# A change to a kernel

A Trainium2 kernel in Tile for eight cores. Each change is traced through the code before it is run; then its result is given, and at the end why.

## The inputs

From the reference program:

~~~python
D_MODEL = 1024
BATCH = 1
SEQ = 1024
DEPTH = 1
GRID_W = 64
CTX_LEN = 256
HEAD_DIM = 64
ATTN_HEADS = 8
ATTN_KV_HEADS = 2
GQA_GROUP = ATTN_HEADS // ATTN_KV_HEADS
RET_HEADS = 8
ATTN_WIDTH = ATTN_HEADS * HEAD_DIM
KV_WIDTH = ATTN_KV_HEADS * HEAD_DIM
RET_WIDTH = RET_HEADS * HEAD_DIM
MIX_WIDTH = ATTN_WIDTH + RET_WIDTH
IN_PROJ_WIDTH = ATTN_WIDTH + 2 * KV_WIDTH + 4 * RET_WIDTH
SPLITS = (ATTN_WIDTH, ATTN_WIDTH + KV_WIDTH, ATTN_WIDTH + 2 * KV_WIDTH,
          ATTN_WIDTH + 2 * KV_WIDTH + RET_WIDTH, ATTN_WIDTH + 2 * KV_WIDTH + 2 * RET_WIDTH,
          ATTN_WIDTH + 2 * KV_WIDTH + 3 * RET_WIDTH)
FFN_HIDDEN = -(-8 * D_MODEL // (3 * 256)) * 256
N_MOD = 6
QBLOCK = 128
RET_CHUNK = 128
ROPE_BASE = 10000.0
ATTN_SCALE = HEAD_DIM ** -0.5
EPS = 1e-6
kernel_name = 'hybrid_gqa_retention_dit_block'
_drawn_inputs = setup_float32
def setup_float32(seed: int = 0) -> dict:
    key = jax.random.key(0)
    ks = jax.random.split(key, 18)
    D = D_MODEL
    nrm = lambda k, shape: jax.random.normal(k, shape, jnp.float32)
    w = lambda k, shape, fan_in, g=1.0: nrm(k, shape) * (g * fan_in ** -0.5)
    gain = lambda k, shape: 1.0 + 0.05 * nrm(k, shape)
    gammas = 1.0 - 2.0 ** (-5.0 - jnp.arange(RET_HEADS, dtype=jnp.float32))
    base = jnp.log(-jnp.log(gammas))
    return {
        'x': nrm(ks[0], (BATCH, SEQ, D)),
        'c': nrm(ks[1], (BATCH, D)),
        'ctx': nrm(ks[2], (BATCH, CTX_LEN, D)),
        'c_ctx': nrm(ks[3], (D,)),
        'w_mod': w(ks[4], (DEPTH, D, N_MOD * D), D, 0.5),
        'b_mod': 0.02 * nrm(ks[5], (DEPTH, N_MOD * D)),
        'g_pre_mix': gain(ks[6], (DEPTH, D)),
        'g_post_mix': gain(ks[7], (DEPTH, D)),
        'g_pre_ffn': gain(ks[8], (DEPTH, D)),
        'g_post_ffn': gain(ks[9], (DEPTH, D)),
        'w_in': w(ks[10], (DEPTH, D, IN_PROJ_WIDTH), D),
        'q_norm_g': gain(ks[11], (DEPTH, HEAD_DIM)),
        'k_norm_g': gain(ks[12], (DEPTH, HEAD_DIM)),
        'ret_decay_fwd': base + 0.1 * nrm(ks[13], (DEPTH, RET_HEADS)),
        'ret_decay_bwd': base + 0.1 * nrm(ks[14], (DEPTH, RET_HEADS)),
        'w_out': w(ks[15], (DEPTH, MIX_WIDTH, D), MIX_WIDTH),
        'w_ffn_in': w(ks[16], (DEPTH, D, 2 * FFN_HIDDEN), D),
        'w_ffn_out': w(ks[17], (DEPTH, FFN_HIDDEN, D), FFN_HIDDEN),
    }
def setup_float32(seed=0):
    import zlib
    import numpy as np
    out = dict(_drawn_inputs(seed))
    spreads = {}
    factors = {'g_post_mix': 3.746,
     'g_pre_ffn': 2.991,
     'g_post_ffn': 3.8,
     'q_norm_g': 8.0,
     'k_norm_g': 8.0}
    for name, (base, spread) in spreads.items():
        noise = np.random.default_rng([zlib.crc32(name.encode()), seed]).standard_normal(out[name].shape)
        drawn = base * np.exp(spread * noise) if base else spread * noise
        out[name] = __import__('jax').numpy.asarray(drawn.astype(out[name].dtype))
    for name, factor in factors.items():
        out[name] = (out[name] * factor).astype(out[name].dtype)
    return out
def setup_inputs():
    return {k: jnp.asarray(v).astype(jnp.bfloat16) for k, v in setup_float32(0).items()}
~~~

## The kernel

This version passes the check below. Parts that the changes do not touch are left out, as marked.

~~~python
import numpy as np
import concourse.bass as bass
from concourse import mybir
from concourse.libnrt import PhysicalAddress, get_dma_mask_from_physical, logical_to_physical_core_id
BF = mybir.dt.bfloat16
H16 = mybir.dt.float16
F32 = mybir.dt.float32
ACT = mybir.ActivationFunctionType
OP = mybir.AluOpType
AX = mybir.AxisListType
ET = mybir.EngineType
EPS = 1e-6
D = 1024
HID = 2816
ALL = [list(range(8))]
DEPTH = 3
WBUFS = 17
def input_shard_spec():
    eight = ("core_a", "core_b", "hbm")
    return {
        "x": (None, eight, None),
        "c": (None, eight),
        "c_ctx": (eight,),
        "w_mod": (None, eight, None),
    }
def _tables():
# ... lines 27 to 35 left out
    posrow = np.concatenate([np.tile(p + 1, (64, 1)), np.tile(128 - p, (64, 1))], axis=0)
    posc = -np.stack([127 - p, p, 255 - p, 127 - p, p, 128 + p, p, p], axis=1)
    tab = np.concatenate([np.eye(128), np.maximum(i - j, 0), np.maximum(j - i, 0), posrow, posc], axis=1)
    return rope, tab.astype(ml_dtypes.bfloat16)
def kernel(tc, ins, outs):
    nc = tc.nc
    V, S, G, T = nc.vector, nc.scalar, nc.gpsimd, nc.tensor
# ... lines 43 to 51 left out
    ):
        n = [0]
        def sb(shape, dt, name, tag=None):
            return cp.tile(shape, dt, name=name, tag=tag or name)
        def tmp(shape, dt, tag, bufs=2):
            n[0] += 1
            return kp.tile(shape, dt, name=f"{tag}_{n[0]}", tag=tag, bufs=bufs)
        def psB(shape=(128, 512), dt=F32, hint="psB"):
            n[0] += 1
            return pp.tile(list(shape), dt, name=f"{hint}{n[0]}", tag="B", bufs=8)
        modr = sb([128, 8, 32], F32, "modr")
        modr2 = sb([128, 8, 32], F32, "modr2")
        KX = sb([65, 8, 256], H16, "KX")
        VX = sb([128, 8, 130], BF, "VX")
        KVr = sb([128, 8, 64], BF, "KVr")
        STr = sb([128, 8, 64], BF, "STr")
# ... lines 68 to 75 left out
        ):
            sems = list(cc.sems)
            def bcast(dst, src, repeat=None, rearrange=None):
                s = sems.pop(0)
                kw = dict(repeat=repeat) if repeat else dict(rearrange=rearrange)
                inc = cc.remote_dma_broadcast_einops(dst, src, remote_sem=s, **kw)
                cc.wait_inc(s, inc, acquire=[dst])
            issued = []
            def dep(d, on, why):
                tc.add_manual_dep(d.ins, on.ins.name, mybir.DependencyInfo(mybir.DependencyClass.Sync, mybir.DependencyReason.DATA), reason=why)
            def wload(dst, src, after=None):
                d = nc.sync.dma_start(out=dst, in_=src)
                if len(issued) >= DEPTH:
                    dep(d, issued[-DEPTH], "pace the weight stream")
                if after is not None:
                    dep(d, after, "behind an exchange")
                issued.append(d)
            def wtile():
                n[0] += 1
                return wp.tile([128, 2048], BF, name=f"w{n[0]}", tag="w")
            def wpiece(src, after=None):
                t = wtile()
                wload(t[:].rearrange("p (k n) -> p k n", k=src.shape[1]) if len(src.shape) == 3 else t[:], src, after)
                return t
            def wblock(src, c0, after=None):
                return [wpiece(src[:, 4 * h:4 * h + 4, c0:c0 + 512], after if h == 0 else None) for h in range(2)]
# ... lines 102 to 115 left out
            tab = sb([128, 520], BF, "tab")
            S.dma_start(out=tab[:], in_=tab_d[:, :])
            dec = sb([128, 18], BF, "dec")
# ... lines 119 to 122 left out
            ropet = sb([128, 128], F32, "ropet")
            G.dma_start(out=ropet[:], in_=rope_d[bass.ds(pid * 128, 128), :])
            G.dma_start(out=dec[:, 16:17], in_=ins["ret_decay_fwd"][0, bass.ds(pid, 1)].partition_broadcast(128))
            G.dma_start(out=dec[:, 17:18], in_=ins["ret_decay_bwd"][0, bass.ds(pid, 1)].partition_broadcast(128))
            KC = sb([65, 2, 256], H16, "KC")
            vpay = sb([128, 2, 65], BF, "vpay")
            VC = sb([128, 2, 2, 65], BF, "VC")
            V.memset(KX[64:65], 1.0)
            V.memset(KC[64:65], 1.0)
            V.memset(vpay[:, :, 64:65], 1.0)
            V.memset(VC[:, :, :, 64:65], 1.0)
            epst = sb([128, 1], F32, "epst")
# ... lines 135 to 137 left out
            ln8 = sb([128, 1], F32, "ln8")
            V.memset(ln8[:], float(np.log(0.125)))
            ident = tab[:, 0:128]
            identh = sb([128, 128], H16, "identh")
            def warm(ps, count):
                w = ps.shape[-1] if len(ps.shape) == 2 else None
                for _ in range(count):
                    T.matmul(ps[:, 0:512], ident, tab[:, 0:512], start=True, stop=True, skip_group_check=True)
            def rstd(ss, width):
                r = tmp([128, width], F32, f"rstd{width}", bufs=4)
                m = tmp([128, width], F32, f"ms{width}", bufs=4)
                S.activation(m[:], ss, ACT.Ln, bias=epst[:])
                S.activation(r[:], m[:], ACT.Exp, scale=-0.5)
                return r
            def sumsq(src, s):
                junk = tmp([128, D], BF, "junk", bufs=1)
                S.activation(junk[:, 0:src.shape[-1]], src, ACT.Square, scale=1.0 / 32, accum_out=s)
# ... lines 155 to 158 left out
            V.reciprocal(ce[:], ce[:])
            V.tensor_tensor(csil[:], ce[:], ccol[:], OP.mult)
            V.tensor_copy(identh[:], ident)
            psm = psB([128, 16, 2])
            for b in range(16):
                T.matmul(psm[:, b, :], wm1[:, b * 128:(b + 1) * 128], csil[:], start=(b == 0), stop=True, skip_group_check=True)
            mod1 = sb([128, 32], F32, "mod1")
# ... lines 166 to 170 left out
            nc.sync.dma_start(out=gqk[:, 64:128], in_=ins["k_norm_g"][0].partition_broadcast(128))
            nc.sync.dma_start(out=gqk[:, 0:64], in_=ins["q_norm_g"][0].partition_broadcast(128))
            w_qa = wblock(win, 0)
            ct = sb([128, 2, D], BF, "ct", tag="s4a")
            wload(ct[:], ins["ctx"][0].rearrange("(t p) d -> p t d", p=128))
            def xhat(src):
                s = tmp([128, 1], F32, "ss", bufs=4)
                sumsq(src, s[:])
                r = rstd(s[:], 1)
                xh = tmp([128, D], H16, "xh", bufs=3)
                V.tensor_scalar(xh[:], src, r[:], None, OP.mult)
                return xh
            def transposes(xh):
                pt = psB([128, 8, 128], H16)
                for k in range(8):
                    T.transpose(pt[:, k, :], xh[:, k * 128:(k + 1) * 128], identh[:])
                return pt
            chT = sb([128, 8, 2, 128], H16, "chT")
            xh = xhat(xt[:])
            vT = sb([128, 80], F32, "vT")
            ptv = psB([128, 80], BF)
            T.transpose(ptv[:], vecs[0:80, :], tab[0:80, 0:80])
            S.activation(vT[:], ptv[:], ACT.Copy)
            ptx = [psB([128, 4, 128], H16) for _ in range(2)]
            for k in range(8):
                T.transpose(ptx[k // 4][:, k % 4, :], xh[:, k * 128:(k + 1) * 128], identh[:])
            m1 = sb([128, 2, 8, 2], F32, "m1")
# ... lines 198 to 200 left out
            Am = sb([128, 8, 2], F32, "Am")
            V.scalar_tensor_tensor(Am[:], m1[:, 1], 1.0, vT[:, 48:56].unsqueeze(2).to_broadcast([128, 8, 2]), OP.add, OP.mult)
            hT = sb([128, 8, 128], H16, "hT", tag="s2b")
            hcT = sb([128, 8, 256], H16, "hcT", tag="s4c")
            for k in range(8):
                if k < 4:
                    V.tensor_scalar(hT[:, k, :], ptx[0][:, k, :], Am[:, k, 0:1], m1[:, 0, k, 0:1], OP.mult, OP.add)
                else:
                    S.activation(hT[:, k, :], ptx[1][:, k - 4, :], ACT.Identity, scale=Am[:, k, 0:1], bias=m1[:, 0, k, 0:1])
            lg = sb([128, 18], F32, "lg")
            S.activation(lg[:, 0:16], dec[:, 0:16], ACT.Exp)
            lgcol = sb([128, 8], F32, "lgcol")
            A1 = sb([128, 8, 128], F32, "A1", tag="s4b")
            A2 = sb([128, 8, 128], F32, "A2", tag="s4a")
            D1 = sb([128, 8, 128], F32, "D1", tag="hid")
            b3 = lambda ap, m: ap.unsqueeze(m).to_broadcast([128, 8, 128])
            G.tensor_copy(lgcol[0:64, :], lg[0:64, 0:8])
            G.tensor_copy(lgcol[64:128, :], lg[64:128, 8:16])
            G.tensor_tensor(A1[:], b3(tab[:, 128:256], 1), b3(lg[:, 0:8], 2), OP.mult)
            Cq, Sq, Ck, Sk = (sb([128, 64], H16, f"rt{i}") for i in range(4))
            def rope_tab(Ct, St, o):
                V.tensor_tensor(Ct[:], ropet[:, 0:64], gqk[:, o:o + 64], OP.mult)
                V.tensor_tensor(St[:, 0:32], ropet[:, 64:96], gqk[:, o + 32:o + 64], OP.mult)
                V.tensor_tensor(St[:, 32:64], ropet[:, 96:128], gqk[:, o:o + 32], OP.mult)
            crs = []
            def ctx_stat(t):
                s = tmp([128, 1], F32, "ss", bufs=4)
                sumsq(ct[:, t, :], s[:])
                crs.append(rstd(s[:], 1))
            def ctx_hat(t):
                xh = tmp([128, D], H16, "xh", bufs=3)
                V.tensor_scalar(xh[:], ct[:, t, :], crs[t][:], None, OP.mult)
                ch.append(xh)
# ... lines 234 to 236 left out
            rope_tab(Cq, Sq, 0)
            gkh = sb([128, 64], H16, "gkh")
            G.tensor_copy(gkh[:], gqk[:, 64:128])
            posc = sb([128, 8], F32, "posc")
            G.tensor_copy(posc[:], tab[:, 512:520])
            ropeb = sb([128, 2, 128], BF, "ropeb")
            G.tensor_copy(ropeb[:, 0, :], ropet[:])
            G.tensor_scalar(ropeb[:, 1, :], ropet[:], 0.125, None, OP.mult)
            def proj(w, ncol, lhs=None, pre=0):
                ps = psB([128, 512], hint="proj")
                warm(ps, pre)
                for k in range(8):
                    if len(w) == 2:
                        r = w[k // 4][:, (k % 4) * 512:(k % 4) * 512 + 512]
                    else:
                        r = w[0][:, k * 256:(k + 1) * 256]
                    T.matmul(ps[:, 0:ncol], hT[:, k, :] if lhs is None else lhs(k), r, start=(k == 0), stop=(k == 7))
                return ps
            def heads(ap):
                return ap.rearrange("p (h e) -> p h e", e=64)
            def squares(ps, H):
                sq = tmp([128, H, 64], F32, f"sq{H}", bufs=1 if H > 2 else 3)
                S.activation(sq[:], ps, ACT.Square, scale=0.125)
                return sq
            def head_ss(sq, H):
                ss = tmp([128, H], F32, f"ssh{H}", bufs=4)
                V.tensor_reduce(ss[:], sq[:], AX.X, OP.add)
                return ss
            def rope(dst, src, Ct, St, H, dt, tag, E=V):
                t1 = tmp([128, H, 64], dt, f"{tag}1", bufs=1)
                t2 = tmp([128, H, 64], dt, f"{tag}2", bufs=1)
                E.tensor_tensor(t1[:], src, Ct.unsqueeze(1).to_broadcast([128, H, 64]), OP.mult)
                for h in range(2):
                    E.tensor_tensor(t2[:, :, 32 * h:32 * h + 32], src[:, :, 32 - 32 * h:64 - 32 * h],
                                    St[:, 32 * h:32 * h + 32].unsqueeze(1).to_broadcast([128, H, 32]), OP.mult)
                E.tensor_tensor(dst, t1[:], t2[:], OP.add)
# ... lines 273 to 280 left out
            rope(krope[:], kraw[:], Ck[:], Sk[:], 2, H16, "rk")
            kn = tmp([128, 2, 64], H16, "kn")
            g_k = V.tensor_tensor(kn[:], krope[:], r[:].unsqueeze(2).to_broadcast([128, 2, 64]), OP.mult)
            pq = proj(w_qa, 512)
            sqq = squares(heads(pq[:]), 8)
            qraw = tmp([128, 8, 64], H16, "qraw", bufs=1)
            S.activation(qraw[:], heads(pq[:]), ACT.Copy)
# ... lines 288 to 291 left out
            V.tensor_copy(kpay[:], pt[:].rearrange("p a b -> p (a b)"))
            bcast(KX[0:64], kpay[:], repeat="R p f -> S p R f")
            bcast(VX[:], vpay[:].rearrange("p a b -> p (a b)"), repeat="R p f -> S p R f")
            w_kr = wblock(win, 1280)
            w_vr = wblock(win, 1792, g_k)
            w_own = sb([128, 8, 128], BF, "w_own")
            G.dma_start(out=w_own[:, :, 0:64], in_=win[:, :, bass.ds(pid * 64 + 1280, 64)])
            G.dma_start(out=w_own[:, :, 64:128], in_=win[:, :, bass.ds(pid * 64 + 1792, 64)])
            G.tensor_tensor(A2[:], b3(tab[:, 256:384], 1), b3(lg[:, 8:16], 2), OP.mult)
            G.tensor_tensor(A1[:], A1[:], A2[:], OP.add)
            G.tensor_tensor(D1[:], b3(tab[:, 384:512], 1), b3(lgcol[:], 2), OP.mult)
            w_gr = wblock(win, 2304)
            w_qr = wblock(win, 768)
            wm2 = [wpiece(wmod[:, 2048 * (1 + i):2048 * (2 + i)]) for i in range(2)]
            w_o = [wblock(wo, 512 * b) for b in range(2)]
            ssq = head_ss(sqq, 8)
            rq = rstd(ssq[:], 8)
            for t in range(2):
                ctx_stat(t)
            qrope = tmp([128, 8, 64], H16, "qrope", bufs=1)
            rope(qrope[:], qraw[:], Cq[:], Sq[:], 8, H16, "rq")
            qn = tmp([128, 8, 64], H16, "qn", bufs=1)
            V.tensor_tensor(qn[:], qrope[:], rq[:].unsqueeze(2).to_broadcast([128, 8, 64]), OP.mult)
            def context_h(ks, E):
                for k in ks:
                    src = chT[:, k].rearrange("p t q -> p (t q)")
                    if E is S:
                        S.activation(hcT[:, k, :], src, ACT.Identity, scale=Am[:, k, 1:2], bias=m1[:, 0, k, 1:2])
                    else:
                        E.tensor_scalar(hcT[:, k, :], src, Am[:, k, 1:2], m1[:, 0, k, 1:2], OP.mult, OP.add)
            dcT = sb([128, 8, 128], BF, "dcT")
            mask = sb([128, 8, 128], BF, "mask")
            def spin(count):
                warm(psB(hint="wm"), count)
            krr = sb([128, 8, 64], BF, "krr")
            kd = sb([128, 8, 2, 64], BF, "kd", tag="s2c")
            wk = sb([128, 8, 2], F32, "wk")
            vr = sb([128, 8, 64], BF, "vr")
            krw = tmp([128, 8, 64], BF, "krw", bufs=1)
            def ret_k():
                pkr = proj(w_kr, 512)
                S.activation(krw[:], heads(pkr[:]), ACT.Copy)
                rope(krr[:], krw[:], ropeb[:, 1, 0:64], ropeb[:, 1, 64:128], 8, BF, "rr", E=G)
                for d in range(2):
                    S.activation(wk[:, :, d], lg[:, 8 * d:8 * d + 8], ACT.Exp, scale=posc[:, d:d + 1])
                for d in range(2):
                    G.tensor_tensor(kd[:, :, d, :], krr[:], wk[:, :, d:d + 1].to_broadcast([128, 8, 64]), OP.mult)
            vrw = tmp([128, 8, 64], BF, "vrw", bufs=1)
            vsum = tmp([128, 8], F32, "vsum", bufs=1)
            QT = sb([65, 8, 128], H16, "QT")
            for hf in range(2):
                pt = psB([64, 4, 128], H16)
                for h in range(4):
                    T.transpose(pt[:, h, :], qn[:, 4 * hf + h, :], identh[:])
                if hf == 0:
                    V.tensor_copy(QT[0:64, 0:4], pt[:])
                else:
                    S.activation(QT[0:64, 4:8], pt[:], ACT.Copy)
            for t in range(2):
                ctx_hat(t)
            def ctx_T(t):
                ptc = transposes(ch[t])
                S.activation(chT[:, :, t, :], ptc[:], ACT.Copy)
            E1 = tmp([128, 8, 128], BF, "xh", bufs=3)
            def masks():
                S.activation(E1[:], A1[:], ACT.Exp, scale=-1.0)
                S.activation(dcT[:], D1[:], ACT.Exp, scale=-1.0)
                G.tensor_tensor(mask[:], E1[:], ident.unsqueeze(1).to_broadcast([128, 8, 128]), OP.add)
            def ret_v():
                pvr = proj(w_vr, 512)
                S.activation(vrw[:], heads(pvr[:]), ACT.Copy)
            def ret_vc():
                V.tensor_reduce(vsum[:], vrw[:], AX.X, OP.add)
                V.tensor_scalar(vsum[:], vsum[:], 1.0 / 64, None, OP.mult)
                G.tensor_tensor(vr[:], vrw[:], vsum[:].unsqueeze(2).to_broadcast([128, 8, 64]), OP.subtract)
# ... lines 367 to 369 left out
            def score_x(h, bs=(0, 1)):
                for b in bs:
                    ps = psB(hint="S")
                    T.matmul(ps[:], QT[0:64, h, :], KXv[0:64, 4 * b:4 * b + 4, h // 4, :], start=True, stop=True)
                    V.tensor_reduce(mx3[:, h, b:b + 1], ps[:], AX.X, OP.max)
            def score_c(h2):
                ps = psB([128, 2, 256], hint="SC")
                for u in range(2):
                    h = 2 * h2 + u
                    T.matmul(ps[:, u, :], QT[0:64, h, :], KC[0:64, h // 4, :], start=(u == 0), stop=True, skip_group_check=True)
                V.tensor_reduce(mx3[:, 2 * h2:2 * h2 + 2, 2], ps[:], AX.X, OP.max)
            def row_max(kv):
                hs = slice(4 * kv, 4 * kv + 4)
                mm = tmp([128, 4], F32, "mm")
                V.tensor_reduce(mm[:], mx3[:, hs, :], AX.X, OP.max)
                V.tensor_scalar(mxn[:, hs], mm[:], -1.0, None, OP.mult)
            def max_row(kv):
                hs = slice(4 * kv, 4 * kv + 4)
                pm = psB([128, 4, 128], hint="pm")
                for u in range(4):
                    T.matmul(pm[64:65, u, :], mxn[:, 4 * kv + u:4 * kv + u + 1], identh[:], start=(u == 0), stop=True, skip_group_check=True)
                S.activation(QT[64:65, hs, :], pm[64:65], ACT.Copy)
            mixT = sb([128, 8, 128], BF, "mixT")
            att = sb([128, 8, 64], BF, "att")
            def attend(kv, fill):
                hs = slice(4 * kv, 4 * kv + 4)
                po = psB([128, 4, 65], hint="po")
                pts = {}
                for kt in range(12):
                    if kt < 10:
                        ps = psB([128, 512], hint="ST")
                        kl = KC[:, kv, kt * 128:(kt + 1) * 128] if kt < 2 else KXv[:, kt - 2, kv, :]
                        T.matmul(ps[:], kl, QT[:, hs, :], start=True, stop=True)
                        PT = tmp([128, 4, 128], BF, "PT", bufs=4)
                        S.activation(PT[:], ps[:].rearrange("p (h q) -> p h q", h=4), ACT.Exp)
                        pts[kt] = PT
                    for f in fill.get(kt, ()):
                        f()
                    if kt > 1:
                        j = kt - 2
                        vv = VC[:, j, kv, :] if j < 2 else VX[:, j - 2, 65 * kv:65 * kv + 65]
                        for u in range(4):
                            T.matmul(po[:, u, :], pts[j][:, u, :], vv, start=(j == 0 and u == 0), stop=(j == 9), skip_group_check=True)
                return po
            def att_norm(kv, po):
                hs = slice(4 * kv, 4 * kv + 4)
                rs = tmp([128, 4, 1], F32, "rs")
                V.reciprocal(rs[:], po[:, :, 64:65])
                V.tensor_tensor(att[:, hs, :], po[:, :, 0:64], rs[:].to_broadcast([128, 4, 64]), OP.mult)
            def att_T(kv):
                pt = psB([128, 2, 128], BF)
                for j in range(2):
                    T.transpose(pt[:, j, :], att[:, 4 * kv + 2 * j:4 * kv + 2 * j + 2, :].rearrange("p a b -> p (a b)"), ident)
                S.activation(mixT[:, 2 * kv:2 * kv + 2, :], pt[:], ACT.Copy)
            knc = []
            def ctx_kv(t):
                pc = proj(w_kv, 256, lambda k, t=t: hcT[:, k, t * 128:(t + 1) * 128])
                sq = squares(heads(pc[:, 0:128]), 2)
                S.activation(VC[:, t, :, 0:64], heads(pc[:, 128:256]), ACT.Copy)
                ss = head_ss(sq, 2)
                cps[t] = (pc, rstd(ss[:], 2))
            cps = {}
            def ctx_kn(t):
                pc, r = cps[t]
                kc1 = tmp([128, 2, 64], H16, "kc1")
                V.tensor_tensor(kc1[:], heads(pc[:, 0:128]), r[:].unsqueeze(2).to_broadcast([128, 2, 64]), OP.mult)
                k2 = tmp([128, 2, 64], H16, "knc")
                V.tensor_tensor(k2[:], kc1[:], gkh[:].unsqueeze(1).to_broadcast([128, 2, 64]), OP.mult)
                knc.append(k2)
            def ctx_kT(t):
                pt = psB([64, 2, 128], H16)
                for h in range(2):
                    T.transpose(pt[:, h, :], knc[t][:, h, :], identh[:])
                S.activation(KC[0:64, :, t * 128:(t + 1) * 128], pt[:], ACT.Copy)
            kdc = sb([128, 2, 2, 64], BF, "kdc")
            vrc = sb([128, 2, 64], BF, "vrc")
            vcs = sb([128, 2], F32, "vcs")
            stf = sb([128, 8, 64], F32, "stf", tag="s2e")
            stb = sb([128, 8, 64], BF, "stb")
            wc = sb([128, 2, 2], F32, "wc")
            gam = sb([128, 1], F32, "gam")
            def own_tables():
                S.activation(lg[:, 16:18], dec[:, 16:18], ACT.Exp)
                for d in range(2):
                    S.activation(gam[64 * d:64 * d + 64, :], lg[64 * d:64 * d + 64, 16 + d:17 + d], ACT.Exp, scale=-128.0)
                    for t in range(2):
                        S.activation(wc[:, d, t:t + 1], lg[:, 16 + d:17 + d], ACT.Exp, scale=posc[:, 2 + 2 * d + t:3 + 2 * d + t], bias=ln8[:])
            def own_proj(t):
                po = psB([128, 128])
                for k in range(8):
                    T.matmul(po[:], hcT[:, k, t * 128:(t + 1) * 128], w_own[:, k, :], start=(k == 0), stop=(k == 7))
                for d in range(2):
                    S.activation(kdc[:, t, d, :], po[:, 0:64], ACT.Copy, scale=wc[:, d, t:t + 1])
                ops_[t] = po
            ops_ = {}
            def own_v(t):
                po = ops_[t]
                V.tensor_reduce(vcs[:, t:t + 1], po[:, 64:128], AX.X, OP.add)
                V.tensor_scalar(vcs[:, t:t + 1], vcs[:, t:t + 1], 1.0 / 64, None, OP.mult)
                V.tensor_scalar(vrc[:, t, :], po[:, 64:128], vcs[:, t:t + 1], None, OP.subtract)
            def own_state():
                st0 = psB([128, 64])
                for t in range(2):
                    T.matmul(st0[:], kdc[:, t].rearrange("p a b -> p (a b)"), vrc[:, t, :], start=(t == 0), stop=(t == 1))
                S.activation(stf[0:64, 0, :], st0[0:64, :], ACT.Copy)
                S.activation(stf[64:128, 0, :], st0[64:128, :], ACT.Copy)
            def send_kv():
                pkv = psB([128, 8, 64])
                for h in range(8):
                    T.matmul(pkv[:, h, :], kd[:, h].rearrange("p a b -> p (a b)"), vr[:, h, :], start=(h == 0), stop=True, skip_group_check=True)
                kvs = sb([128, 8, 64], BF, "kvs")
                S.activation(kvs[:], pkv[:], ACT.Copy)
                bcast(KVr[:], kvs[:], rearrange="R p S f -> S p R f")
            KVs = sb([128, 8, 64], BF, "KVs")
            def order_kv():
                G.tensor_copy(KVs[0:64], KVr[0:64])
                G.tensor_copy(KVs[64:128], KVr[64:128, ::-1, :])
            def scan():
                for c in range(7):
                    V.scalar_tensor_tensor(stf[:, c + 1, :], stf[:, c, :], gam[:], KVs[:, c, :], OP.mult, OP.add)
                V.tensor_copy(stb[0:64], stf[0:64])
                V.tensor_copy(stb[64:128], stf[64:128, ::-1, :])
                bcast(STr[:], stb[:], rearrange="R p S f -> S p R f")
# ... lines 493 to 497 left out
            inn = sb([128, 2, 4, 128], BF, "inn")
            mod2 = sb([128, 32], F32, "mod2")
            gs = sb([128, 512], F32, "gs")
            def ret_q():
                pqr = proj(w_qr, 512)
                qrw = tmp([128, 8, 64], BF, "krw", bufs=1)
                S.activation(qrw[:], heads(pqr[:]), ACT.Copy)
                rope(qrr[:], qrw[:], ropeb[:, 0, 0:64], ropeb[:, 0, 64:128], 8, BF, "rr", E=G)
                G.tensor_copy(qq[:], qrr[:].unsqueeze(2).to_broadcast([128, 8, 2, 64]))
            def mod_2():
                psm = psB([128, 32])
                for b in range(32):
                    T.matmul(psm[:, b:b + 1], wm2[b // 16][:, (b % 16) * 128:(b % 16) * 128 + 128], csil[:, 0:1], start=(b == 0), stop=True, skip_group_check=True)
                S.activation(mod2[:], psm[:], ACT.Copy)
                bcast(modr2[:], mod2[:], repeat="R p f -> S p R f")
            th = tmp([128, 512], F32, "sl")
            gp = []
            def gate_p():
                pg = proj(w_gr, 512)
                gp.append(pg)
                V.tensor_scalar(th[:], pg[:], -80.0, None, OP.max)
            def gate_s():
                S.activation(th[:], th[:], ACT.Exp, scale=-1.0)
                S.activation(th[:], th[:], ACT.Ln, bias=onet[:])
                S.activation(th[:], th[:], ACT.Exp, scale=-1.0)
            def gate_m():
                V.tensor_tensor(gs[:], th[:], gp[0][:], OP.mult)
            def ret_kT():
                pt = psB([128, 4, 128], BF)
                for j in range(4):
                    T.transpose(pt[:, j, :], krr[:, 2 * j:2 * j + 2, :].rearrange("p a b -> p (a b)"), ident)
                S.activation(kT[:], pt[:], ACT.Copy)
            def ret_qT():
                pt = psB([128, 8, 128], BF)
                for h in range(8):
                    T.transpose(pt[:, h, :], qq[:, h].rearrange("p a b -> p (a b)"), ident)
                V.tensor_copy(qT[:], pt[:])
                V.tensor_tensor(qdT[:], qT[:], dcT[:], OP.mult)
            def inner(par):
                pi = psB([128, 4, 128])
                rows = slice(64 * par, 64 * par + 64)
                for j in range(4):
                    T.matmul(pi[:, j, :], kT[rows, j, :], qT[rows, 2 * j + par, :], start=(j == 0), stop=True, skip_group_check=True)
                V.tensor_tensor(inn[:, par], pi[:], mask[:].rearrange("p (j t) q -> p t j q", t=2)[:, par], OP.mult)
# ... lines 542 to 558 left out
            def grow_ev(g, r):
                t = sb([128, D], BF, f"Grow{g}")
                for b in range(2):
                    V.tensor_copy(t[:, 512 * b:512 * b + 512], r[b][:])
                Grow.append(t)
            def grow(g):
                grow_ev(g, grow_mm(g))
            Grow = []
            prs = {}
            def ret_out():
                pr = psB([128, 8, 64])
                prs[0] = pr
                for h in range(8):
                    T.matmul(pr[:, h, :], inn[:, h % 2, h // 2, :], vr[:, h, :], start=(h == 0), stop=False, skip_group_check=True)
                for h in range(8):
                    T.matmul(pr[:, h, :], qdT[:, h, :], STr[:, h, :], start=False, stop=True, skip_group_check=True)
                prs[1] = squares(pr[:], 8)
            score_x(0)
            score_x(1)
            score_x(2)
            ret_k()
            score_x(3)
            ctx_T(0)
            ctx_T(1)
            own_tables()
            context_h((0, 1, 2, 3), V)
            context_h((4, 5, 6, 7), S)
            score_x(4)
            ret_v()
            masks()
            ctx_kv(0)
            score_x(5, (0,))
            ret_vc()
            ctx_kn(0)
            ctx_kv(1)
            score_x(5, (1,))
            ctx_kn(1)
            own_proj(0)
            own_proj(1)
            score_x(6)
            ctx_kT(0)
            ctx_kT(1)
            send_kv()
            score_c(0)
            score_c(1)
            row_max(0)
            gate_p()
            own_v(0)
            max_row(0)
            score_x(7)
            score_c(2)
            score_c(3)
            own_v(1)
            row_max(1)
            gate_s()
            gate_m()
            ret_q()
            po0 = attend(0, {2: [own_state, order_kv, scan], 3: [lambda: max_row(1)], 5: [ret_kT], 7: [mod_2]})
            att_norm(0, po0)
            po1 = attend(1, {1: [mod_2sum], 2: [ret_qT], 3: [lambda: att_T(0)], 4: [lambda: inner(0)], 5: [lambda: inner(1)], 6: [lambda: grow(0)]})
            ret_out()
            att_norm(1, po1)
            att_T(1)
# ... lines 622 to 628 left out
            def out_half(half, b):
                for k4 in range(4):
                    T.matmul(pm[b][:], mixT[:, 4 * half + k4, :], w_o[b][half][:, 512 * k4:512 * k4 + 512],
                             start=(half == 0 and k4 == 0), stop=(half == 1 and k4 == 3))
# ... lines 633 to 642 left out
            def rstd_pair(srcs):
                p = tmp([128, 2], F32, "pair")
                sumsq(srcs[0], p[:, 0:1])
                sumsq(srcs[1], p[:, 1:2])
                e = tmp([128, 1], F32, "paire")
                V.tensor_scalar(e[:], p[:, 0:1], EPS, None, OP.add)
                m = tmp([128, 1], F32, "ms1", bufs=4)
                r = tmp([128, 1], F32, "rstd1", bufs=4)
                S.activation(m[:], p[:, 1:2], ACT.Ln, bias=e[:])
                S.activation(r[:], m[:], ACT.Exp, scale=-0.5)
                return r
# ... lines 654 to 680 left out
            hid = sb([128, 22, 128], BF, "hid")
# ... lines 682 to 698 left out
                V.tensor_tensor(hid[:, 4 * j:4 * j + nt, :], sl[:], pab[1][:], OP.mult)
            S.preload_act_table_set("natural_log_exp_and_others")
            py = [psB(hint="y") for _ in range(2)]
            for j in range(11):
                w2 = wpiece(wf[:, 2 * j:2 * j + 2, :])
                for u in range(2):
                    k = 2 * j + u
                    for b in range(2):
                        T.matmul(py[b][:], hid[:, k, :], w2[:, 1024 * u + 512 * b:1024 * u + 512 * b + 512],
                                 start=(k == 0), stop=(k == 21))
            r = rstd_pair([py[0][:], py[1][:]])
            for b in range(2):
                V.tensor_tensor(nres[:, hv[b]], py[b][:], Grow[1][:, hv[b]], OP.mult)
            yo = sb([128, D], BF, "yo", tag="s2b")
# ... lines 713 to 732 left out
~~~

## The check

Each version is built for the chip and then run in the instruction-level simulator with its race detector on. The run must end, and the outputs must be finite and agree with the reference within bounds. A version can fail by a data race, a semaphore race, a deadlock, NaN or inf, wrong values, a read of memory that it has not written, or a refusal by the build. The simulator fills memory that was never written with NaN and refuses most reads of bytes that still belong to an earlier tile. Tile gives a tile its slot at its first write; tiles of one tag take their slots in the order in which the code first writes them, while other ready work may be reordered; a deadlock over slots is found when the kernel is built. The race detector takes semaphore waits and drains, with what follows from them, as order. Queue order serves between TensorE's matmuls and transposes, except in the row-tile case below; on another engine it does not order a compute instruction's write after an earlier compute instruction's read, whatever the distance. It also counts as data races, when nothing orders them, two engines on one PSUM bank and 32-partition quadrant, reads included; two matmuls from different row tiles of one tiling mode into one bank and quadrant; and two Pool instructions in which different Q7 cores both read or both write the same 16 partitions, the cores being counted from each operand's start partition. A wait on an engine's compute instruction covers its earlier compute instructions. Most reads of SBUF or PSUM bytes last written under another tensor's name are refused, padding included.

## Change 1, to the kernel above

~~~diff
--- before.py
+++ after.py
@@ -14,7 +14,7 @@
 HID = 2816
 ALL = [list(range(8))]
 DEPTH = 3
-WBUFS = 17
+WBUFS = 18
 def input_shard_spec():
     eight = ("core_a", "core_b", "hbm")
     return {
@@ -61,7 +61,7 @@
             return pp.tile(list(shape), dt, name=f"{hint}{n[0]}", tag="B", bufs=8)
         modr = sb([128, 8, 32], F32, "modr")
         modr2 = sb([128, 8, 32], F32, "modr2")
-        KX = sb([65, 8, 256], H16, "KX")
+        KX = sb([128, 8, 256], H16, "KX")
         VX = sb([128, 8, 130], BF, "VX")
         KVr = sb([128, 8, 64], BF, "KVr")
         STr = sb([128, 8, 64], BF, "STr")
@@ -124,11 +124,15 @@
             G.dma_start(out=ropet[:], in_=rope_d[bass.ds(pid * 128, 128), :])
             G.dma_start(out=dec[:, 16:17], in_=ins["ret_decay_fwd"][0, bass.ds(pid, 1)].partition_broadcast(128))
             G.dma_start(out=dec[:, 17:18], in_=ins["ret_decay_bwd"][0, bass.ds(pid, 1)].partition_broadcast(128))
-            KC = sb([65, 2, 256], H16, "KC")
+            KC = sb([128, 2, 256], H16, "KC")
+            QT = sb([128, 8, 128], H16, "QT")
             vpay = sb([128, 2, 65], BF, "vpay")
             VC = sb([128, 2, 2, 65], BF, "VC")
-            V.memset(KX[64:65], 1.0)
-            V.memset(KC[64:65], 1.0)
+            one2 = float(np.array([1, 1], np.float16).view(np.float32)[0])
+            def f32v(ap):
+                return ap.rearrange("p a b -> p (a b)").bitcast(F32)
+            V.memset(f32v(KX[64:128]), 0.0)
+            V.memset(f32v(KX[64:65]), one2)
             V.memset(vpay[:, :, 64:65], 1.0)
             V.memset(VC[:, :, :, 64:65], 1.0)
             epst = sb([128, 1], F32, "epst")
@@ -159,6 +163,9 @@
             V.reciprocal(ce[:], ce[:])
             V.tensor_tensor(csil[:], ce[:], ccol[:], OP.mult)
             V.tensor_copy(identh[:], ident)
+            V.memset(f32v(QT[64:128]), 0.0)
+            V.memset(f32v(KC[64:128]), 0.0)
+            V.memset(f32v(KC[64:65]), one2)
             psm = psB([128, 16, 2])
             for b in range(16):
                 T.matmul(psm[:, b, :], wm1[:, b * 128:(b + 1) * 128], csil[:], start=(b == 0), stop=True, skip_group_check=True)
@@ -171,6 +178,7 @@
             nc.sync.dma_start(out=gqk[:, 64:128], in_=ins["k_norm_g"][0].partition_broadcast(128))
             nc.sync.dma_start(out=gqk[:, 0:64], in_=ins["q_norm_g"][0].partition_broadcast(128))
             w_qa = wblock(win, 0)
+            w_kr = wblock(win, 1280)
             ct = sb([128, 2, D], BF, "ct", tag="s4a")
             wload(ct[:], ins["ctx"][0].rearrange("(t p) d -> p t d", p=128))
             def xhat(src):
@@ -185,12 +193,34 @@
                 for k in range(8):
                     T.transpose(pt[:, k, :], xh[:, k * 128:(k + 1) * 128], identh[:])
                 return pt
-            chT = sb([128, 8, 2, 128], H16, "chT")
             xh = xhat(xt[:])
             vT = sb([128, 80], F32, "vT")
             ptv = psB([128, 80], BF)
             T.transpose(ptv[:], vecs[0:80, :], tab[0:80, 0:80])
             S.activation(vT[:], ptv[:], ACT.Copy)
+            lg = sb([128, 18], F32, "lg")
+            lgcol = sb([128, 8], F32, "lgcol")
+            wk = sb([128, 8, 2], F32, "wk")
+            wc = sb([128, 2, 2], F32, "wc")
+            gam = sb([128, 1], F32, "gam")
+            A1 = sb([128, 8, 128], F32, "A1", tag="s4b")
+            A2 = sb([128, 8, 128], F32, "A2", tag="s4a")
+            D1 = sb([128, 8, 128], F32, "D1", tag="hid")
+            posc = sb([128, 8], F32, "posc")
+            ropeb = sb([128, 2, 128], BF, "ropeb")
+            b3 = lambda ap, m: ap.unsqueeze(m).to_broadcast([128, 8, 128])
+            G.tensor_copy(posc[:], tab[:, 512:520])
+            G.tensor_copy(ropeb[:, 0, :], ropet[:])
+            G.tensor_scalar(ropeb[:, 1, :], ropet[:], 0.125, None, OP.mult)
+            S.activation(lg[:], dec[:], ACT.Exp)
+            for d in range(2):
+                S.activation(gam[64 * d:64 * d + 64, :], lg[64 * d:64 * d + 64, 16 + d:17 + d], ACT.Exp, scale=-128.0)
+            for d in range(2):
+                S.activation(wk[:, :, d], lg[:, 8 * d:8 * d + 8], ACT.Exp, scale=posc[:, d:d + 1])
+            G.tensor_tensor(A1[:], b3(tab[:, 128:256], 1), b3(lg[:, 0:8], 2), OP.mult)
+            G.tensor_tensor(A2[:], b3(tab[:, 256:384], 1), b3(lg[:, 8:16], 2), OP.mult)
+            G.tensor_copy(lgcol[0:64, :], lg[0:64, 0:8])
+            G.tensor_copy(lgcol[64:128, :], lg[64:128, 8:16])
             ptx = [psB([128, 4, 128], H16) for _ in range(2)]
             for k in range(8):
                 T.transpose(ptx[k // 4][:, k % 4, :], xh[:, k * 128:(k + 1) * 128], identh[:])
@@ -207,16 +237,6 @@
                     V.tensor_scalar(hT[:, k, :], ptx[0][:, k, :], Am[:, k, 0:1], m1[:, 0, k, 0:1], OP.mult, OP.add)
                 else:
                     S.activation(hT[:, k, :], ptx[1][:, k - 4, :], ACT.Identity, scale=Am[:, k, 0:1], bias=m1[:, 0, k, 0:1])
-            lg = sb([128, 18], F32, "lg")
-            S.activation(lg[:, 0:16], dec[:, 0:16], ACT.Exp)
-            lgcol = sb([128, 8], F32, "lgcol")
-            A1 = sb([128, 8, 128], F32, "A1", tag="s4b")
-            A2 = sb([128, 8, 128], F32, "A2", tag="s4a")
-            D1 = sb([128, 8, 128], F32, "D1", tag="hid")
-            b3 = lambda ap, m: ap.unsqueeze(m).to_broadcast([128, 8, 128])
-            G.tensor_copy(lgcol[0:64, :], lg[0:64, 0:8])
-            G.tensor_copy(lgcol[64:128, :], lg[64:128, 8:16])
-            G.tensor_tensor(A1[:], b3(tab[:, 128:256], 1), b3(lg[:, 0:8], 2), OP.mult)
             Cq, Sq, Ck, Sk = (sb([128, 64], H16, f"rt{i}") for i in range(4))
             def rope_tab(Ct, St, o):
                 V.tensor_tensor(Ct[:], ropet[:, 0:64], gqk[:, o:o + 64], OP.mult)
@@ -237,11 +257,7 @@
             rope_tab(Cq, Sq, 0)
             gkh = sb([128, 64], H16, "gkh")
             G.tensor_copy(gkh[:], gqk[:, 64:128])
-            posc = sb([128, 8], F32, "posc")
-            G.tensor_copy(posc[:], tab[:, 512:520])
-            ropeb = sb([128, 2, 128], BF, "ropeb")
-            G.tensor_copy(ropeb[:, 0, :], ropet[:])
-            G.tensor_scalar(ropeb[:, 1, :], ropet[:], 0.125, None, OP.mult)
+            G.tensor_tensor(A1[:], A1[:], A2[:], OP.add)
             def proj(w, ncol, lhs=None, pre=0):
                 ps = psB([128, 512], hint="proj")
                 warm(ps, pre)
@@ -281,6 +297,9 @@
             rope(krope[:], kraw[:], Ck[:], Sk[:], 2, H16, "rk")
             kn = tmp([128, 2, 64], H16, "kn")
             g_k = V.tensor_tensor(kn[:], krope[:], r[:].unsqueeze(2).to_broadcast([128, 2, 64]), OP.mult)
+            for d in range(2):
+                for t in range(2):
+                    S.activation(wc[:, d, t:t + 1], lg[:, 16 + d:17 + d], ACT.Exp, scale=posc[:, 2 + 2 * d + t:3 + 2 * d + t], bias=ln8[:])
             pq = proj(w_qa, 512)
             sqq = squares(heads(pq[:]), 8)
             qraw = tmp([128, 8, 64], H16, "qraw", bufs=1)
@@ -292,13 +311,10 @@
             V.tensor_copy(kpay[:], pt[:].rearrange("p a b -> p (a b)"))
             bcast(KX[0:64], kpay[:], repeat="R p f -> S p R f")
             bcast(VX[:], vpay[:].rearrange("p a b -> p (a b)"), repeat="R p f -> S p R f")
-            w_kr = wblock(win, 1280)
             w_vr = wblock(win, 1792, g_k)
             w_own = sb([128, 8, 128], BF, "w_own")
             G.dma_start(out=w_own[:, :, 0:64], in_=win[:, :, bass.ds(pid * 64 + 1280, 64)])
             G.dma_start(out=w_own[:, :, 64:128], in_=win[:, :, bass.ds(pid * 64 + 1792, 64)])
-            G.tensor_tensor(A2[:], b3(tab[:, 256:384], 1), b3(lg[:, 8:16], 2), OP.mult)
-            G.tensor_tensor(A1[:], A1[:], A2[:], OP.add)
             G.tensor_tensor(D1[:], b3(tab[:, 384:512], 1), b3(lgcol[:], 2), OP.mult)
             w_gr = wblock(win, 2304)
             w_qr = wblock(win, 768)
@@ -306,59 +322,51 @@
             w_o = [wblock(wo, 512 * b) for b in range(2)]
             ssq = head_ss(sqq, 8)
             rq = rstd(ssq[:], 8)
-            for t in range(2):
-                ctx_stat(t)
             qrope = tmp([128, 8, 64], H16, "qrope", bufs=1)
             rope(qrope[:], qraw[:], Cq[:], Sq[:], 8, H16, "rq")
             qn = tmp([128, 8, 64], H16, "qn", bufs=1)
             V.tensor_tensor(qn[:], qrope[:], rq[:].unsqueeze(2).to_broadcast([128, 8, 64]), OP.mult)
-            def context_h(ks, E):
-                for k in ks:
-                    src = chT[:, k].rearrange("p t q -> p (t q)")
-                    if E is S:
+            hcp = [None, None]
+            def ctx_T(t):
+                for k in range(8):
+                    if t == 0 and k % 4 == 0:
+                        hcp[k // 4] = psB([128, 4, 2, 128], H16)
+                    T.transpose(hcp[k // 4][:, k % 4, t, :], ch[t][:, k * 128:(k + 1) * 128], identh[:])
+            def context_h():
+                for k in (0, 4, 1, 5, 2, 6, 3, 7):
+                    src = hcp[k // 4][:, k % 4].rearrange("p t q -> p (t q)")
+                    if k >= 4:
                         S.activation(hcT[:, k, :], src, ACT.Identity, scale=Am[:, k, 1:2], bias=m1[:, 0, k, 1:2])
                     else:
-                        E.tensor_scalar(hcT[:, k, :], src, Am[:, k, 1:2], m1[:, 0, k, 1:2], OP.mult, OP.add)
+                        V.tensor_scalar(hcT[:, k, :], src, Am[:, k, 1:2], m1[:, 0, k, 1:2], OP.mult, OP.add)
             dcT = sb([128, 8, 128], BF, "dcT")
             mask = sb([128, 8, 128], BF, "mask")
             def spin(count):
                 warm(psB(hint="wm"), count)
             krr = sb([128, 8, 64], BF, "krr")
             kd = sb([128, 8, 2, 64], BF, "kd", tag="s2c")
-            wk = sb([128, 8, 2], F32, "wk")
             vr = sb([128, 8, 64], BF, "vr")
             krw = tmp([128, 8, 64], BF, "krw", bufs=1)
-            def ret_k():
-                pkr = proj(w_kr, 512)
+            def ret_k(pkr):
                 S.activation(krw[:], heads(pkr[:]), ACT.Copy)
                 rope(krr[:], krw[:], ropeb[:, 1, 0:64], ropeb[:, 1, 64:128], 8, BF, "rr", E=G)
-                for d in range(2):
-                    S.activation(wk[:, :, d], lg[:, 8 * d:8 * d + 8], ACT.Exp, scale=posc[:, d:d + 1])
                 for d in range(2):
                     G.tensor_tensor(kd[:, :, d, :], krr[:], wk[:, :, d:d + 1].to_broadcast([128, 8, 64]), OP.mult)
             vrw = tmp([128, 8, 64], BF, "vrw", bufs=1)
             vsum = tmp([128, 8], F32, "vsum", bufs=1)
-            QT = sb([65, 8, 128], H16, "QT")
+            spin(5)
+            pkr = proj(w_kr, 512)
             for hf in range(2):
                 pt = psB([64, 4, 128], H16)
                 for h in range(4):
                     T.transpose(pt[:, h, :], qn[:, 4 * hf + h, :], identh[:])
-                if hf == 0:
-                    V.tensor_copy(QT[0:64, 0:4], pt[:])
-                else:
-                    S.activation(QT[0:64, 4:8], pt[:], ACT.Copy)
-            for t in range(2):
-                ctx_hat(t)
-            def ctx_T(t):
-                ptc = transposes(ch[t])
-                S.activation(chT[:, :, t, :], ptc[:], ACT.Copy)
+                V.tensor_copy(QT[0:64, 4 * hf:4 * hf + 4], pt[:])
             E1 = tmp([128, 8, 128], BF, "xh", bufs=3)
             def masks():
                 S.activation(E1[:], A1[:], ACT.Exp, scale=-1.0)
                 S.activation(dcT[:], D1[:], ACT.Exp, scale=-1.0)
                 G.tensor_tensor(mask[:], E1[:], ident.unsqueeze(1).to_broadcast([128, 8, 128]), OP.add)
-            def ret_v():
-                pvr = proj(w_vr, 512)
+            def ret_v(pvr):
                 S.activation(vrw[:], heads(pvr[:]), ACT.Copy)
             def ret_vc():
                 V.tensor_reduce(vsum[:], vrw[:], AX.X, OP.add)
@@ -370,13 +378,13 @@
             def score_x(h, bs=(0, 1)):
                 for b in bs:
                     ps = psB(hint="S")
-                    T.matmul(ps[:], QT[0:64, h, :], KXv[0:64, 4 * b:4 * b + 4, h // 4, :], start=True, stop=True)
+                    T.matmul(ps[:], QT[:, h, :], KXv[:, 4 * b:4 * b + 4, h // 4, :], start=True, stop=True)
                     V.tensor_reduce(mx3[:, h, b:b + 1], ps[:], AX.X, OP.max)
             def score_c(h2):
                 ps = psB([128, 2, 256], hint="SC")
                 for u in range(2):
                     h = 2 * h2 + u
-                    T.matmul(ps[:, u, :], QT[0:64, h, :], KC[0:64, h // 4, :], start=(u == 0), stop=True, skip_group_check=True)
+                    T.matmul(ps[:, u, :], QT[:, h, :], KC[:, h // 4, :], start=(u == 0), stop=True, skip_group_check=True)
                 V.tensor_reduce(mx3[:, 2 * h2:2 * h2 + 2, 2], ps[:], AX.X, OP.max)
             def row_max(kv):
                 hs = slice(4 * kv, 4 * kv + 4)
@@ -446,14 +454,6 @@
             vcs = sb([128, 2], F32, "vcs")
             stf = sb([128, 8, 64], F32, "stf", tag="s2e")
             stb = sb([128, 8, 64], BF, "stb")
-            wc = sb([128, 2, 2], F32, "wc")
-            gam = sb([128, 1], F32, "gam")
-            def own_tables():
-                S.activation(lg[:, 16:18], dec[:, 16:18], ACT.Exp)
-                for d in range(2):
-                    S.activation(gam[64 * d:64 * d + 64, :], lg[64 * d:64 * d + 64, 16 + d:17 + d], ACT.Exp, scale=-128.0)
-                    for t in range(2):
-                        S.activation(wc[:, d, t:t + 1], lg[:, 16 + d:17 + d], ACT.Exp, scale=posc[:, 2 + 2 * d + t:3 + 2 * d + t], bias=ln8[:])
             def own_proj(t):
                 po = psB([128, 128])
                 for k in range(8):
@@ -498,8 +498,7 @@
             inn = sb([128, 2, 4, 128], BF, "inn")
             mod2 = sb([128, 32], F32, "mod2")
             gs = sb([128, 512], F32, "gs")
-            def ret_q():
-                pqr = proj(w_qr, 512)
+            def ret_q(pqr):
                 qrw = tmp([128, 8, 64], BF, "krw", bufs=1)
                 S.activation(qrw[:], heads(pqr[:]), ACT.Copy)
                 rope(qrr[:], qrw[:], ropeb[:, 0, 0:64], ropeb[:, 0, 64:128], 8, BF, "rr", E=G)
@@ -512,8 +511,7 @@
                 bcast(modr2[:], mod2[:], repeat="R p f -> S p R f")
             th = tmp([128, 512], F32, "sl")
             gp = []
-            def gate_p():
-                pg = proj(w_gr, 512)
+            def gate_p(pg):
                 gp.append(pg)
                 V.tensor_scalar(th[:], pg[:], -80.0, None, OP.max)
             def gate_s():
@@ -573,49 +571,67 @@
                 for h in range(8):
                     T.matmul(pr[:, h, :], qdT[:, h, :], STr[:, h, :], start=False, stop=True, skip_group_check=True)
                 prs[1] = squares(pr[:], 8)
-            score_x(0)
-            score_x(1)
-            score_x(2)
-            ret_k()
-            score_x(3)
+            def steps(w, done):
+                box = []
+                def step(k):
+                    if k == 0:
+                        box.append(psB(hint="proj"))
+                    T.matmul(box[0][:], hT[:, k, :], w[k // 4][:, (k % 4) * 512:(k % 4) * 512 + 512], start=(k == 0), stop=(k == 7))
+                    if k == 7:
+                        done(box[0])
+                return [lambda k=k: step(k) for k in range(8)]
+            def run(*fs):
+                for f in fs:
+                    f()
+            def sx(h, b):
+                return lambda: score_x(h, (b,))
+            ctx_stat(0)
+            run(sx(0, 0), sx(0, 1))
+            ret_k(pkr)
+            ctx_stat(1)
+            run(sx(1, 0))
+            ctx_hat(0)
+            run(sx(1, 1))
+            ctx_hat(1)
+            run(sx(2, 0))
             ctx_T(0)
+            run(sx(2, 1))
             ctx_T(1)
-            own_tables()
-            context_h((0, 1, 2, 3), V)
-            context_h((4, 5, 6, 7), S)
-            score_x(4)
-            ret_v()
+            run(sx(3, 0))
+            context_h()
+            sv = steps(w_vr, ret_v)
+            run(*sv[0:4])
+            run(sx(3, 1))
+            run(*sv[4:8])
+            ctx_kv(0)
+            run(sx(4, 0))
+            ret_vc()
+            ctx_kv(1)
+            ctx_kn(0)
+            own_proj(0)
+            run(sx(4, 1))
+            ctx_kn(1)
+            own_proj(1)
             masks()
-            ctx_kv(0)
-            score_x(5, (0,))
-            ret_vc()
-            ctx_kn(0)
-            ctx_kv(1)
-            score_x(5, (1,))
-            ctx_kn(1)
-            own_proj(0)
-            own_proj(1)
-            score_x(6)
+            sg = steps(w_gr, gate_p)
+            run(*sg[0:2])
             ctx_kT(0)
+            run(sx(5, 0))
             ctx_kT(1)
-            send_kv()
+            run(*sg[2:5])
             score_c(0)
             score_c(1)
             row_max(0)
-            gate_p()
-            own_v(0)
+            run(*sg[5:8])
+            send_kv()
             max_row(0)
-            score_x(7)
-            score_c(2)
-            score_c(3)
-            own_v(1)
-            row_max(1)
-            gate_s()
-            gate_m()
-            ret_q()
-            po0 = attend(0, {2: [own_state, order_kv, scan], 3: [lambda: max_row(1)], 5: [ret_kT], 7: [mod_2]})
+            sq_ = steps(w_qr, ret_q)
+            run(*sq_[0:4])
+            po0 = attend(0, {0: sq_[4:6] + [sx(5, 1)], 1: sq_[6:8] + [sx(6, 0)], 2: [sx(6, 1)], 3: [sx(7, 0)], 4: [sx(7, 1)],
+                             5: [lambda: score_c(2)], 6: [lambda: score_c(3), lambda: row_max(1)],
+                             7: [lambda: own_v(0), lambda: own_v(1), mod_2], 8: [lambda: max_row(1)], 9: [own_state, order_kv, scan]})
             att_norm(0, po0)
-            po1 = attend(1, {1: [mod_2sum], 2: [ret_qT], 3: [lambda: att_T(0)], 4: [lambda: inner(0)], 5: [lambda: inner(1)], 6: [lambda: grow(0)]})
+            po1 = attend(1, {1: [ret_kT], 2: [gate_s], 3: [lambda: att_T(0), gate_m], 4: [ret_qT], 6: [lambda: inner(0)], 7: [lambda: inner(1), mod_2sum], 8: [lambda: grow(0)]})
             ret_out()
             att_norm(1, po1)
             att_T(1)
@@ -699,13 +715,21 @@
                 V.tensor_tensor(hid[:, 4 * j:4 * j + nt, :], sl[:], pab[1][:], OP.mult)
             S.preload_act_table_set("natural_log_exp_and_others")
             py = [psB(hint="y") for _ in range(2)]
+            last = []
             for j in range(11):
                 w2 = wpiece(wf[:, 2 * j:2 * j + 2, :])
+                if j >= 9:
+                    last.append(w2)
+                    continue
                 for u in range(2):
                     k = 2 * j + u
                     for b in range(2):
                         T.matmul(py[b][:], hid[:, k, :], w2[:, 1024 * u + 512 * b:1024 * u + 512 * b + 512],
                                  start=(k == 0), stop=(k == 21))
+            for b in range(2):
+                for k in range(18, 22):
+                    T.matmul(py[b][:], hid[:, k, :], last[k // 2 - 9][:, 1024 * (k % 2) + 512 * b:1024 * (k % 2) + 512 * b + 512],
+                             start=False, stop=(k == 21))
             r = rstd_pair([py[0][:], py[1][:]])
             for b in range(2):
                 V.tensor_tensor(nres[:, hv[b]], py[b][:], Grow[1][:, hv[b]], OP.mult)
~~~

### Trace

1. Hunks in order.
 - `WBUFS` 17→18: weight pool, 4096 bytes a slot.
 - `KX`, `KC`, `QT` become 128 partitions; rows 64–127 are set through `f32v`, row 64 of KX and KC to `one2`.
 - `w_kr` loads before `ct`.
 - `chT` goes. `lg`, `gam`, `wk`, `wc`, A1, A2, lgcol, posc and ropeb work moves earlier. A2 shares tag "s4a" with `ct`.
 - `ctx_T` transposes into two banks `hcp`, which `context_h` reads directly.
 - `spin(5)` and `pkr` come early; QT's copies both go on V.
 - `score_x`/`score_c` contract over 128 rows.
 - `own_tables` goes; projections are cut into `steps`; the schedule and the `attend` fills are new.
 - The last two FFN pieces are ordered by bank.

2. Space. `chT` was 8·2·128·2 = 4096 bytes; one more w slot is 2048·2 = 4096. KX, KC and QT keep their bytes per partition, since a tile of fewer partitions reserves the bytes on all 128. Growth is 0.

3. Memset views. KX[64:128] is 8·256 = 2048 fp16 = 1024 fp32; KC gives 256, QT 512; all whole words. `one2` has bits 0x3C003C00, a normal fp32, so each word holds two fp16 ones. The zero and one memsets overlap on row 64 on V in the same tensor, and Tile tracks that WAW. Start partition 64 with 64 rows is a legal span.

4. Are rows 65–127 read unwritten? `QT[:, h, :]` reads rows 0–63 (both V copies, hf 0 and 1), row 64 (zero until `max_row`) and 65–127 (zero). KX rows 0–63 come from `bcast`; the rest come from the memsets. KC rows 0–63 come from `ctx_kT(0)` and `(1)`, both before `score_c(0)`. Every byte has a writer.

5. Does row 64 spoil the maxima? It adds 1·QT[64]. `max_row(0)` writes only heads 0–3. The schedule runs sx(0..3, both), `score_c(0)`, `score_c(1)`, then `row_max(0)` and `max_row(0)`. Later scores are of heads 4–7: sx(4,0), sx(4,1), sx(5,0) before attend(0), then sx(5,1) at kt 0, sx(6,0) at 1, sx(6,1) at 2, sx(7,·) at 3 and 4, `score_c(2)` at 5, `score_c(3)` and `row_max(1)` at 6, and `max_row(1)` only at 8. Their row 64 is still 0. All 12 mx3 entries of heads 4–7 are there before `row_max(1)`, and attend(1) follows kt 8.

6. Slot "s4a". `wload(ct[:] ...)` is the first write, then A2's multiply, now in code before ct's readers `ctx_stat` and `ctx_hat`. Does A2 wait on work that needs A2? Its release needs ctx_hat(1), which needs crs, ct and an xh slot: xh tiles 1, 2, 3 fit bufs=3 without E1. crs needs S only. sx(1,1), ahead of it on V in code, needs KX, QT and kpay, none from A2, A1 or mask. So there is no data cycle. A2 is only unready, and Tile may take other ready work on Pool ahead of it (`posc`, lgcol, gkh, D1, weights). A1 += A2 and E1 come after.

7. Pool cores. `lgcol[64:128]` reads lg[64:128, 8:16] from core 0, while A2 reads the same bytes with core 4. Is the pair ordered? D1 reads lgcol, which Pool wrote, so Pool waits on those copies before D1. D1's slot is free and its inputs are early, while A2 must await ctx_hat(1), behind the KX exchange in code; so D1 stands ahead of A2 and its wait covers the copy. A1 reads lg columns 0:8 of the same partitions, so it meets the same question. On the printed lines this pair closes.

8. `hcp`. Each is 4·2·128·2 = 2048 bytes, one bank. ctx_T(0) makes hcp[0] at k=0 and hcp[1] at k=4; ctx_T(1) fills t=1. Each transpose writes 128 fp16 at unit step on 256-byte boundaries, so pairs are aligned words, and clearing the bits spares the other data, by the Trainium skill's PSUM page. `context_h` reads hcp[0] on V (k<4) and hcp[1] on S (k≥4): different banks. All eight hcT blocks are written: 0,4,1,5,2,6,3,7.

9. `steps`. k=0 makes the box with start, k=7 stops and calls `done`. Lambdas bind k by default. sv 0:4 and 4:8, sg 0:2, 2:5, 5:8 and sq_ 0:4, 4:6, 6:8 each cover 0–7 once. Interleaved matmuls use other tiles, hence other banks, so no `first_mm` clears a partial sum.

10. PSUM slots, 8 of tag B. pkr is freed in `ret_k`. After sv, pc0 and pc1 go with ctx_kn. The long-lived tiles are own po 0 and 1 (until own_v at kt 7) and pg (until `gate_m`). At sq_[0:4] pqr makes four; `ret_q` at kt 1 frees it, and po at kt 2 brings it back to four. Every other tile in the changed schedule is freed by readers that need no later PSUM tile. In attend(1) held tiles are pg, po1 and transients, and pg leaves at kt 3. There is room.

11. Moved reads. `lg[:]` reads all 18 columns of dec: 16 and 17 by printed DMAs; the columns 0–15 load is left out, but the removed line also read it under that name. `wk` needs posc, copied above. `wc` uses ln8 and posc, both earlier, and precedes own_proj. own_v(0),(1) at kt 7 precede own_state at 9; `send_kv` precedes `order_kv`. ret_vc follows sv's end and precedes send_kv.

12. Exchanges. `sems.pop(0)` now goes to mod2 before STr; every core runs the same code, and the count is unchanged. STr is read only in `ret_out`, modr2 in `mod_2sum` (left out) at kt 7, before grow(0) at 8 (grow_mm left out).

13. Attention operands. `KC[:, kv, ...]`, `KXv[:, ...]` and `QT[:, hs, :]` now all have 128 rows, with row 64 supplying 1·(−max). KXv's definition is left out; its uses index partitions and the same free dims. gate_s at kt 2 follows gate_p, and gate_m precedes the gate's use after ret_out.

14. Weights. Moving `w_kr` keeps pacing on `issued[-3]`, and `w_vr` waits on g_k, which needs none of the later loads.

15. FFN tail. j=9,10 append to `last`; k=18..21 gives last[0],last[0],last[1],last[1] with 1024·(k%2). k=0 started both banks; stop is at 21. Each bank gets 22 terms.

16. Weighing. Nothing printed fails. The riskiest new access is A2's write in ct's slot with its Pool neighbours; ct's release through `ctx_hat(1)` and D1's wait on lgcol close it. The full-height reads of KX and QT close on the memsets of rows 64–127. The forecast is a pass.

Verdict before the run: it passes the check (chance of passing: 80 in 100).

### Result

The version deadlocked.

~~~text
concourse.bass_interp.DeadlockException: Deadlock detected!
Tile A2_227 (needed by I-240, InstTensorTensor from kernel.py::221) is waiting for a slot of tag 's4a' of pool 'cst' (bufs=1); all of that tag's slots are held by ct_206.
Tile w209_1206 (needed by I-1207, InstDMACopy from kernel.py::87) is waiting for a slot of tag 'w' of pool 'wts' (bufs=18); all of that tag's slots are held by w201_1127, w202_1129, w203_1131, w204_1133, w208_1204, w30_340, w31_342, w32_348, w33_350, w34_352, w35_354, w36_356, w37_358, w38_360, w39_362, w3_193, w40_364, w41_366.
If the tiles on a line above must be live at the same time, raise bufs= for their tag or give some of them another tag.
Core 0, ins I-241, InstTensorCopy from kernel.py::222 deadlocked waiting for instruction I-240, InstTensorTensor from kernel.py::221 to start in instruction I-241
Core 0, ins I-242, InstTensorCopy from kernel.py::223 deadlocked waiting for instruction I-241, InstTensorCopy from kernel.py::222 to start in instruction I-242
Core 0, ins I-280, InstTensorCopy from kernel.py::259 deadlocked waiting for instruction I-242, InstTensorCopy from kernel.py::223 to start in instruction I-280
Core 0, ins I-281, InstTensorTensor from kernel.py::260 deadlocked waiting for instruction I-240, InstTensorTensor from kernel.py::221 to complete in instruction I-281
Core 0, ins I-281, InstTensorTensor from kernel.py::260 deadlocked waiting for instruction I-280, InstTensorCopy from kernel.py::259 to start in instruction I-281
Core 0, ins I-336, InstRemoteDMABroadcastHostgenTriggerAnt from kernel.py::81 deadlocked waiting for instruction I-281, InstTensorTensor from kernel.py::260 to start in instruction I-336
Core 0, ins I-337, InstRemoteWaitInc from kernel.py::82 deadlocked waiting for instruction I-336, InstRemoteDMABroadcastHostgenTriggerAnt from kernel.py::81 to complete in instruction I-337
[cut]
~~~

## Trying a fix

A2_227 needs slot 's4a', held by ct_206 until `ctx_hat(1)`. Change 1 put A2's multiply (I-240) before the exchanges: Pool's I-241, I-242, I-280 and I-281 (`A1 += A2`) queue behind it, then the broadcast trigger I-336. The V reductions coded before `ctx_hat(1)` need KX, so ct never frees. Stalled consumers explain the 'w' line; the rest is cut. A2 needs a slot free of ct. "s4c" is the same 4096 bytes; hcT writes it only in `context_h`, after the A1 sum, and A2 stays early. Adjacent A2 and `lgcol[64:128]` would then read the same lg bytes through cores 4 and 0, and D1's later wait does not order them, so that copy goes to S as a precaution.

~~~diff
--- before.py
+++ after.py
@@ -205,5 +205,5 @@
             gam = sb([128, 1], F32, "gam")
             A1 = sb([128, 8, 128], F32, "A1", tag="s4b")
-            A2 = sb([128, 8, 128], F32, "A2", tag="s4a")
+            A2 = sb([128, 8, 128], F32, "A2", tag="s4c")
             D1 = sb([128, 8, 128], F32, "D1", tag="hid")
             posc = sb([128, 8], F32, "posc")
@@ -221,5 +221,5 @@
             G.tensor_tensor(A2[:], b3(tab[:, 256:384], 1), b3(lg[:, 8:16], 2), OP.mult)
             G.tensor_copy(lgcol[0:64, :], lg[0:64, 0:8])
-            G.tensor_copy(lgcol[64:128, :], lg[64:128, 8:16])
+            S.activation(lgcol[64:128, :], lg[64:128, 8:16], ACT.Copy)
             ptx = [psB([128, 4, 128], H16) for _ in range(2)]
             for k in range(8):
~~~

A2 no longer waits for ct, so Pool reaches the KX trigger and the reductions can run. hcT waits only for the A1 sum, which precedes the exchanges. Space does not grow, and the copy on S removes the pair of different Pool cores. A left-out tile of "s4c" may hold the slot early, and the deadlock may have hidden a race or another slot cycle in the new schedule. A pass is more likely than not. Chance of passing: 72 in 100.

The patched version passed the check.

The pass confirms that taking A2 out of ct's slot cures the cycle; nothing was run on a chip. The multiply stays early and the w pool keeps 18 slots; A2's sum must now end before hcT is written. The two reads of lg are not "Adjacent": `G.tensor_copy(lgcol[0:64, :], lg[0:64, 0:8])` stands between. No run moved A2 to "s4c" with that copy left on Pool, so the need for the copy on S is not proven.

## Why change 1 failed

The rule is the one under "The check": a tag's tiles are first written in code order, so a write moved up to an occupied slot still waits for that tile's last reader. In this kernel a left-out line, `tc.manual_schedule`, lists all five engines, so the waiting write also holds what follows it on its engine. Before the change, A2's multiply stood after the KX and VX broadcasts, and both `ctx_hat` calls stood before `score_x(0)`. The printed messages show the Pool half of the cycle; the V half is read from the code. `cc.wait_inc` by default holds no engine, but the score matmuls read KX, named in `acquire=[dst]`, and so wait for its count, and their reductions stand on V ahead of `ctx_hat(1)`.

On a chip. The build stops while the instructions are being ordered, so no program exists and nothing reaches a chip.

The trace in hindsight. Step 6 asked the right question and closed it wrongly: "sx(1,1), ahead of it on V in code, needs KX, QT and kpay, none from A2". It followed KX's data but not the Pool work ahead of its broadcast, and it let Pool take lgcol, gkh and D1 ahead of A2. The printed order showed A2's multiply and the A1 add before `bcast(KX[0:64], ...)`, and ct's readers interleaved with `sx`; what remained was to ask which queue issues the broadcast and whether the queues keep the code's order.

Step 7 leaned on the same freedom: "D1 stands ahead of A2". D1 reads lgcol, whose copies the message queues behind A2, so its wait cannot order that pair. The patched version takes `lgcol[64:128]` off Pool, so its pass does not show whether the pair would have been refused. Step 16 repeated both closures.

To carry over. When a first write into a tag whose slots are all held moves ahead of an exchange, check whether any reader that must finish before a slot is released is queued behind work that needs that exchange's data, and whether the exchange's trigger queues behind the waiting write. If both hold, the engines' orders are fixed, as `tc.manual_schedule` fixes them here, and no other slot of the tag comes free, the build deadlocks.
